# A change to a kernel

A Trainium2 kernel in raw Bass. Each change is traced through the code before it is run; then its result is given, and at the end why.

## The inputs

From the reference program:

~~~python
D_MODEL = 1024
BATCH = 1
SEQ = 128
DEPTH = 2
DEC_BATCH = 1
DEC_SEQ = 1024
PAST_LEN = 256
GRID_W = 64
HG_HEADS = 4
HG_DK = 64
HG_DV = 64
HG_QK = HG_HEADS * HG_DK
HG_W = HG_HEADS * HG_DV
DA_HEADS = 4
DA_DQK = 64
DA_DV = 2 * DA_DQK
DA_QK = 2 * DA_HEADS * DA_DQK
DA_W = DA_HEADS * DA_DV
HY_W = D_MODEL - HG_W - DA_W
HY_ORDER = 2
HY_SHORT = 3
HY_POS_EMB = 33
HY_HIDDEN = 64
HY_SHORT_DECAY_PCT = 0.3
HY_LONG_DECAY_PCT = 1.5
HY_TARGET = 1e-2
N_EXPERTS = 16
EC_CAPACITY_FACTOR = 2
D_FF_EXPERT = 1024
N_MOD = 6
CHUNK = 32
Q_BLOCK = 128
ROPE_BASE = 10000.0
NORM_EPS = 1e-6
IN_SIZES = (HG_QK, HG_QK, HG_QK, HG_W, HG_W, DA_QK, DA_QK, DA_W, (HY_ORDER + 1) * HY_W)
D_IN = 3 * HG_QK + 2 * HG_W + 2 * DA_QK + DA_W + (HY_ORDER + 1) * HY_W
kernel_name = 'hybrid_diffusion_step'
F32 = jnp.float32
~~~

The reference program's inputs, by name, type and shape:

~~~text
x_prompt: float32 [1, 128, 1024]
x_sample: float32 [1, 1024, 1024]
c: float32 [1, 1024]
cache_diff_k: float32 [1, 2, 4, 2, 256, 64]
cache_diff_v: float32 [1, 2, 4, 256, 128]
state_hgrn: float32 [1, 2, 2, 4, 64, 64]
c_ctx: float32 [1024]
norm_g: float32 [2, 2, 1024]
final_norm_g: float32 [1024]
w_mod: float32 [2, 1024, 6144]
b_mod: float32 [2, 6144]
w_in: float32 [2, 1024, 3584]
w_out: float32 [2, 1024, 1024]
hgrn_lb_logits: float32 [2, 2, 256]
hgrn_norm_g: float32 [2, 64]
diff_lambda: float32 [2, 4, 64]
diff_subln_g: float32 [2, 128]
hy_conv_w: float32 [2, 3, 768]
hy_conv_b: float32 [2, 768]
hy_filt_w1: float32 [2, 33, 64]
hy_filt_b1: float32 [2, 64]
hy_filt_w2: float32 [2, 64, 64]
hy_filt_b2: float32 [2, 64]
hy_filt_w3: float32 [2, 64, 1024]
hy_filt_freq: float32 [2, 2, 64]
hy_skip: float32 [2, 2, 256]
w_router: float32 [2, 1024, 16]
w_gate: float32 [2, 16, 1024, 1024]
w_up: float32 [2, 16, 1024, 1024]
w_down: float32 [2, 16, 1024, 1024]
~~~

## The kernel

This version passes the check below. Parts that the changes do not touch are left out, as marked.

~~~python
import math
from contextlib import ExitStack, contextmanager
import numpy as np
import concourse.bass as bass
from concourse import mybir
F32 = mybir.dt.float32
U32 = mybir.dt.uint32
I32 = mybir.dt.int32
ALU = mybir.AluOpType
ACT = mybir.ActivationFunctionType
AX = mybir.AxisListType
P = 128
D = 1024
KD = D // P
LAT, CTX = 1024, 128
TOK = LAT + CTX
NT = TOK // P
LT = LAT // P
# ... lines 19 to 23 left out
DQ = 64
DV = 128
HYW = 256
HID = 64
POS = 33
E = 16
E2 = 32 + E
CAP_L, CAP_P = 2 * LAT // E, 2 * CTX // E
CAP = CAP_L + CAP_P
FF = 1024
EPS = 1e-6
LEVELS = [64, 32, 16, 8, 4, 2, 1]
TC = 384
LAM_INIT = [0.8 - 0.6 * math.exp(-0.3 * l) for l in range(DEPTH)]
class Count:
    def __init__(self, sem):
        self.sem, self.n = sem, 0
    def done(self, ins):
        self.n += 1
        ins.then_inc(self.sem, 1)
        return self.n
    def then_wait(self, engine, ins):
        self.done(ins)
        engine.wait_ge(self.sem, self.n)
# ... lines 48 to 55 left out
def stage(nc, m, *names):
    with ExitStack() as ctx:
        sems = {n: ctx.enter_context(nc.semaphore(f"{n}_{m.turn % 2}")) for n in names if n[:3] != "sw_"}
        sems.update({n: m.sw_sems[n] for n in names if n[:3] == "sw_"})
        soft = [n for n in names if n[:3] == "sw_"]
        clear(nc, m.used)
        m.held.close()
        with nc.Block(no_gpsimd_drain=not soft) as block:
            yield block, sems
        if soft:
            nc.gpsimd.dma_reset()
            nc.all_engine_barrier()
        m.used = [s.num for s in sems.values()]
        m.turn += 1
        m.held = ctx.pop_all()
# ... lines 71 to 74 left out
    for slot, b in enumerate(W_ORDER):
# ... lines 76 to 80 left out
PIECES = projection_pieces()
# ... lines 82 to 85 left out
def project_and_recur(nc, m, l):
# ... lines 87 to 126 left out
    with stage(nc, m, *HG_NAMES, *PR_NAMES, *AT_NAMES) as (block, s):
        @block.sync
        def _(sp):
# ... lines 130 to 135 left out
            for d in range(2):
                for ct in range(2):
                    for hh in range(2):
                        r, cols = slice(hh * DQ, (hh + 1) * DQ), slice(hh * DQ, (hh + 1) * DQ)
                        sp.dma_start(m.S[d][r, ct, 0 if d == 0 else LT - 1, cols], m.d["state"][l, d, ct, r, :])\
                            .then_inc(s["state_loaded"], 16)
            def load_w(slot):
                if slot < len(W_ORDER):
                    sp.wait_ge(s["done"], end_of(W_ORDER[slot - 2]))
                    sp.dma_start(m.Wr[:, slot % 2], w_in_block(m, l, slot)).then_inc(s[f"w_loaded{slot % 2}"], 16)
# ... lines 146 to 211 left out
        def _(pe):
            order = iter(range(len(PIECES)))
            def piece():
                p = next(order)
                slot, b, jj, q = PIECES[p]
                if slot >= 2:
                    pe.wait_ge(s[f"w_loaded{slot % 2}"], 16 * (slot // 2))
# ... lines 219 to 228 left out
                last.then_inc(s["done"], 1)
            def turn_keys(i):
# ... lines 231 to 233 left out
                src = (m.E if i < 2 else m.X)[:, i % 2]
# ... lines 235 to 326 left out
        def _(act):
            c = Count(s["act_step"])
            order = iter(range(len(PIECES)))
            def evict():
                p = next(order)
                slot, b, jj, q = PIECES[p]
                act.wait_ge(s["done"], p + 1)
                at, cols = (6 + p % 2) * 512, slice(q * TC, (q + 1) * TC)
                func, scale = ACT.Copy, 1.0
# ... lines 336 to 353 left out
                else:
                    if b == 5 and jj == 0 and q == 0:
                        act.wait_ge(s["s_stored"], 128)
                    out, scale = m.aqk[:, (b - 5) * 2 + jj, cols], DQ ** -0.5 if b < 7 else 1.0
                width = 256 if b in TOK_BLOCKS else TC
                nc.scalar.activation(out, m.ps[:, at:at + width], func, scale=scale).then_inc(s["taken"], 1)
                return p + 1
            def softplus(i, out, first):
# ... lines 362 to 364 left out
                nc.scalar.activation(T2[i], T2[i], ACT.Ln, bias=1.0).then_inc(s[out], 1)
            act.wait_ge(s["dve_small"], 2)
            nc.scalar.activation(lb[:, 12:16], lb[:, 12:16], ACT.Exp, scale=-1.0).then_inc(s["act_small"], 1)
            act.wait_ge(s["act_small"], 1)
            nc.scalar.activation(lb[:, 12:16], lb[:, 12:16], ACT.Ln, bias=1.0).then_inc(s["act_small"], 1)
# ... lines 370 to 378 left out
            for i in range(4):
                act.wait_ge(s["logsig"], i + 1)
                nc.scalar.activation(T2[i], T1[i], ACT.Abs, bias=lb[:, 32 + i:33 + i]).then_inc(s["diff"], 1)
# ... lines 382 to 391 left out
            for i in range(4):
                act.wait_ge(s["act_step"], c.n - 3 + i)
                nc.scalar.activation(T2[i], T2[i], ACT.Ln, bias=1.0).then_inc(s["softplus_d"], 1)
# ... lines 395 to 398 left out
            def take(i):
                act.wait_ge(s["transposed"], i + 1)
                nc.scalar.activation(m.ke_t[:, :, i, :],
                                     m.ps[:, (i % 2) * 1536:(i % 2) * 1536 + TOK].rearrange("p (c n) -> p c n", n=P),
                                     ACT.Copy).then_inc(s["keys_taken"], 1)
# ... lines 404 to 481 left out
        def _(dve):
# ... lines 483 to 581 left out
            def place(n):
# ... lines 583 to 592 left out
                half = (1 if d == 0 else 0) if lev < len(LEVELS) else lev - len(LEVELS)
# ... lines 594 to 652 left out
def conv_weights(m, j, both=False):
# ... lines 654 to 658 left out
def attention(nc, m, l):
# ... lines 660 to 668 left out
    def rounds(qt):
# ... lines 670 to 675 left out
    banks = [m.ps[:, 1024 * g:1024 * (g + 1)].rearrange("p (mp x) -> p mp x", mp=2)[:, :, 0:b - a]
             for g, (a, b) in enumerate(GROUPS)]
    SHORT_AT = {4: (0, 0), 8: (0, 1), 12: (0, 2), 16: (1, 0), 20: (1, 1), 24: (1, 2)}
    with stage(nc, m, "spectra_loaded", "z_loaded0", "z_loaded1", "z_loaded2", "centred", "tapped", "scores0", "scores1", "scores2", "step", "peak", "probs0", "probs1", "probs2", "ratio", "combined",
# ... lines 680 to 691 left out
        def _(pe):
# ... lines 693 to 704 left out
            def turn(n, r):
# ... lines 706 to 716 left out
                last.then_inc(s["turned"], 1)
# ... lines 718 to 748 left out
        def _(dve):
# ... lines 750 to 766 left out
            def combine(n):
# ... lines 768 to 782 left out
            def short(j, step):
                z, o = m.z[j], m.hv[j]
                if step == 0:
# ... lines 786 to 788 left out
                    last.then_inc(s["centred"], 1)
                    return
                spans = [(a, b, w) for a, b, w, _ in conv_weights(m, j, True)]
                if step == 1:
                    dve.wait_ge(s["centred"], j + 1)
# ... lines 794 to 809 left out
        def _(act):
            def probs(n, g):
                if n >= (n_late if g else NJ):
                    return
                if g == 0:
                    act.wait_ge(s["peak"], n + 1)
                    if n >= 2:
                        act.wait_ge(s["turned"], first_round[n - 1])
                a, b = GROUPS[g] if n < n_late else (0, CTX)
                for mp in range(2):
                    nc.scalar.activation(m.prob[:, n % 2, mp, a:b], banks[g][:, mp, 0:b - a], ACT.Exp,
                                         bias=m.nmax[:, n, mp:mp + 1], accum_out=m.sums[:, n, mp, g:g + 1])\
                        .then_inc(s[f"probs{g}"], 1)
            def take(n, r):
# ... lines 824 to 826 left out
                act.wait_ge(s["turned"], first_round[n] + r + 1)
                if n >= 2 and r == 0:
                    act.wait_ge(s["valued"], n - 1)
                nc.scalar.activation(m.aT[:, n % 2, js[0]:js[-1] + 1, :].rearrange("p a b -> p (a b)"),
                                     m.ps[:, 3072:3072 + len(js) * P], ACT.Copy).then_inc(s["taken"], 1)
            def out(n):
# ... lines 833 to 836 left out
                nc.scalar.activation(m.o_att[:, qt, h * DV:(h + 1) * DV], m.ps[:, 3584:3584 + DV], ACT.Identity,
                                     scale=m.rsum[:, n, 0:1]).then_inc(s["row_out"], 1)
# ... lines 839 to 843 left out
                probs(n, 2)
                take(n - 1, 1)
                take(n - 1, 2)
                probs(n + 1, 0)
MAGIC = 12582912.0
# ... lines 849 to 871 stand in the diff
    return sum(engine in TAKERS[PAIRS[i][0]] for i in range(q + 1))
def modulate_filter_norm(nc, m, l):
    NBUF, PC = 3, 512
    HB = NMOD * D // PC
    G = KD // 4
    HT = TOK // 2
    GATE_BLOCKS = (4, 5)
    GATE = PAIRS.index(("gate", 0, 0))
    LAST_OF = [PAIRS.index(("early", 0, ft)) for ft in range(2)]
    def banks(q):
        n = q - (q > GATE)
        return 2048 if q == GATE else (n % 2) * 1024
    def slot(t):
        return 3 if t == LT else (t + 1) % 3
    def x_loads(t):
        return 1 if t == LT else t // 3 + 1
    TURNED = {b: i + 1 for i, b in enumerate(x for x in range(HB) if x not in GATE_BLOCKS)}
    with stage(nc, m, *(f"w_loaded{b}" for b in range(NBUF)), "w_used", "rows_kept", "turned", "mod_kept", "mod_shaped", "step",
               "cond_ready", "mod_small", "small_loaded", "pos_loaded", "decay_loaded", "w3_folded", "biased", "hidden",
               "argued", "reduced", "sine", "taps_done", "taps", "absolute", "magnitude", "added", "edge_rows",
               "table", "unit0", "unit1", "unit2", "unit3", "unit8", "spectrum", "taken_dve", "taken_act", "fold_step", "folded",
               "gate_bias", "gate_rows", "stored", "x_loaded0", "x_loaded1", "x_loaded2", "x_loaded3", "squared", "mean", "root",
               "inverse", "row_normed", "transposed", "h_ready", "h_ready_act", "next_w") as (block, s):
        def wait_taken(engine, q):
            for who in TAKERS[PAIRS[q][0]]:
                engine.wait_ge(s[f"taken_{who}"], takes_done(who, q))
        @block.sync
        def _(sp):
# ... lines 900 to 918 left out
            for t in range(3):
                sp.dma_start(m.xbuf3[:, slot(t)], m.x_in(l)[t * P:(t + 1) * P, :])\
                    .then_inc(s[f"x_loaded{slot(t)}"], 16)
# ... lines 922 to 937 left out
            wait_taken(sp, PAIRS.index(("ctx", 0, 0)))
# ... lines 939 to 956 left out
        def _(pe):
            def turn(b):
# ... lines 959 to 964 left out
                last.then_inc(s["turned"], 1)
# ... lines 966 to 987 left out
            def taps(p):
                for dd in range(2):
# ... lines 990 to 992 left out
                    if len(TAP_PAIRS[p]) == 1:
                        for half, c0 in ((0, HT - HID), (1, 0)):
                            r = slice(half * HID, (half + 1) * HID)
                            last = nc.tensor.matmul(m.ps[r, dd * 1024:dd * 1024 + 512], m.hy_h[r, c0:c0 + HID], w[r],
                                                    start=True, stop=True)
                    else:
                        for half, t in enumerate(TAP_PAIRS[p]):
                            r, c0 = slice(half * HID, (half + 1) * HID), t * P - half * HT
                            at = dd * 1024 + half * 512
                            last = nc.tensor.matmul(m.ps[:, at:at + 512], m.hy_h[r, c0:c0 + P], w[r], start=True,
                                                    stop=True)
                    last.then_inc(s["taps_done"], 1)
# ... lines 1005 to 1012 stand in the diff
                src = m.xbuf8 if t == LT else m.xbuf3[:, slot(t)]
                for k in range(KD):
                    last = nc.tensor.transpose(m.ps[:, 2048 + k * P:2048 + (k + 1) * P],
                                               src[:, k * P:(k + 1) * P], m.ident[:, :])
# ... lines 1017 to 1028 left out
            for p in range(len(TAP_PAIRS)):
                taps(p)
                if p in (2, 4):
                    modulate(1 + p // 2)
            for q, (kind, part, ft) in enumerate(PAIRS):
                base = banks(q)
                if q < 2:
                    pe.wait_ge(s["taps"], 2 * len(TAP_PAIRS))
                elif q != GATE:
                    wait_taken(pe, max(i for i in range(q) if i != GATE and banks(i) == base))
                if kind in ("late", "early") and part == 0 or kind == "ctx":
                    pe.wait_ge(s["edge_rows"], 1)
                if kind == "ctx":
                    pe.wait_ge(s["table"], 16)
                    for n in range(2):
                        last = nc.tensor.matmul(m.ps[:, base + n * 512:base + (n + 1) * 512], m.ctx_table[:, n, :],
                                                m.fu[:, n, LT, :], start=True, stop=True)
                elif kind == "gate":
                    pe.wait_ge(s["rows_kept"], GATE_BLOCKS[-1] + 1)
                    for i, b in enumerate(GATE_BLOCKS):
                        last = nc.tensor.matmul(m.ps[32 * i:32 * i + E, base:base + 512], m.select_e[:, :],
                                                m.mod_rows[:, b % 2, :], start=True, stop=True)
                elif kind == "sum":
                    pe.wait_ge(s["added"], LT - 1)
                    for g, mag in enumerate((m.mag_sum, m.mag_ctx)):
                        for n in range(4):
                            at = base + 4 * g + n
                            last = nc.tensor.matmul(m.ps[:, at:at + 1], mag[:, n * P:(n + 1) * P], m.ones[:, 0:1],
# ... lines 1057 to 1082 left out
        def _(act):
            def keep(b):
                act.wait_ge(s["w_used"], b + 1)
                if b - 2 in GATE_BLOCKS:
                    act.wait_ge(s["spectrum"], GATE + 1)
                elif b >= 2:
                    act.wait_ge(s["turned"], TURNED[b - 2])
# ... lines 1090 to 1102 left out
            def squares(t):
                n = X_ORDER.index(t)
                act.wait_ge(s[f"x_loaded{slot(t)}"], 16 * x_loads(t))
# ... lines 1106 to 1111 left out
            def shape_h(t):
# ... lines 1113 to 1117 left out
                for k in range(4):
                    last = nc.scalar.activation(m.hT[:, k, t * P:(t + 1) * P], m.ps[:, 2048 + k * P:2048 + (k + 1) * P],
                                                ACT.Identity, bias=m.mod[:, k, g:g + 1],
                                                scale=m.mod[:, KD + k, g:g + 1])
                last.then_inc(s["h_ready_act"], 1)
                if t + 3 < LT:
                    act.wait_ge(s["transposed"], 2 * n + 2)
                    act.dma_start(m.xbuf3[:, slot(t)], m.x_in(l)[(t + 3) * P:(t + 4) * P, :])\
                        .then_inc(s[f"x_loaded{slot(t)}"], 16)
            act.wait_ge(s["biased"], 1)
            for layer in range(2):
                act.wait_ge(s["hidden"], layer + 1)
                nc.scalar.activation(m.hy_a[:, :], m.ps[:, 0:HT], ACT.Identity, bias=m.hy_bf[:, layer:layer + 1],
                                     scale=m.hy_bf[:, 2 + layer:3 + layer]).then_inc(s["argued"], 1)
# ... lines 1132 to 1138 left out
            for q, (kind, part, ft) in enumerate(PAIRS):
                base = banks(q)
                if kind == "late":
                    act.wait_ge(s["spectrum"], q + 1)
                    nc.scalar.activation(m.parts[part][ft][0], m.ps[:, base:base + 1024].rearrange("p (h x) -> p h x", h=2),
                                         ACT.Copy).then_inc(s["taken_act"], 1)
# ... lines 1145 to 1162 left out
        def _(dve):
# ... lines 1164 to 1171 left out
            def modulation(b):
                dve.wait_ge(s["turned"], TURNED[b])
                turned = m.ps[:, 3584:4096].rearrange("p (q j r) -> p q r j", q=PC // P, j=4)
                nc.vector.tensor_reduce(m.mod[:, 4 * b:4 * b + 4, :], turned[:, :, 0:2, :], AX.X, ALU.add)\
                    .then_inc(s["mod_kept"], 1)
            def finish_modulation(j0, j1, norm):
# ... lines 1178 to 1180 left out
                c.then_wait(dve, nc.vector.tensor_tensor(m.mod[:, j0:j1, :], m.mod[:, j0:j1, :],
# ... lines 1182 to 1220 left out
            def rows(t):
# ... lines 1222 to 1247 left out
            def take_early(q, part, ft):
                dve.wait_ge(s["spectrum"], q + 1)
                wait_taken(dve, PAIRS.index(("late", part, ft)))
                base = banks(q)
                even, late = m.ps[:, base:base + 512], m.parts[part][ft][0][:, 0]
                c.then_wait(dve, nc.vector.tensor_tensor(m.parts[part][ft][1][:, 0], even, late, ALU.subtract))
                nc.vector.tensor_tensor(late, even, late, ALU.add).then_inc(s["taken_dve"], 1)
            steps = Count(s["fold_step"])
            def fold(ft):
# ... lines 1257 to 1264 left out
                dve.sem_inc(s["folded"], 1)
            def take_gate(q):
                dve.wait_ge(s["spectrum"], q + 1)
                base = banks(q)
                dve.wait_ge(s["gate_bias"], 16)
                for i in range(2):
                    at = slice(32 * i, 32 * i + 2)
                    nc.vector.tensor_tensor(m.gate_bias[at, :], m.ps[at, base:base + 512], m.gate_bias[at, :], ALU.add)\
                        .then_inc(s["gate_rows"], 1)
                dve.wait_ge(s["gate_rows"], 2)
                dve.sem_inc(s["taken_dve"], 1)
            def take_sum(q):
                dve.wait_ge(s["spectrum"], q + 1)
                base = banks(q)
                for g, length in enumerate((LAT, CTX)):
                    at = base + 4 * g
                    c.done(nc.vector.tensor_scalar(m.hy_sum[:, g, :], m.ps[:, at:at + 4], float(length), None, ALU.mult))
                dve.wait_ge(s["step"], c.n)
                scale_conv_weights()
            for q, (kind, part, ft) in enumerate(PAIRS):
                if kind == "early":
                    take_early(q, part, ft)
                elif kind == "gate":
                    take_gate(q)
                elif kind == "sum":
                    take_sum(q)
# ... lines 1291 to 1293 left out
                for what, i in AFTER[q]:
                    if what == "edge":
                        edge_rows()
                    elif what == "abs":
                        magnitude(i)
                    elif what == "norm":
                        rows(i)
                    elif what == "fold":
                        fold(i)
# ... lines 1303 to 1315 left out
def mix_and_norm(nc, m, l):
# ... lines 1317 to 1326 left out
    shift, scale = 3 * KD, 4 * KD
    with stage(nc, m, *(f"unit{p}" for p in range(4)), *(f"inv{p}" for p in range(4)), *(f"z{j}" for j in range(3, 6)),
# ... lines 1329 to 1377 left out
        def _(pe):
# ... lines 1379 to 1430 left out
            def turn(ct):
# ... lines 1432 to 1435 left out
                last.then_inc(s["turned"], 1)
# ... lines 1437 to 1538 left out
        def _(act):
# ... lines 1540 to 1553 left out
            def take(ct):
                act.wait_ge(s["turned"], ct + 1)
# ... lines 1556 to 1559 left out
            def copy_late(n):
# ... lines 1561 to 1563 left out
                nc.scalar.activation(m.late_copy[:, n % 2], late_phases(n % 2), ACT.Copy).then_inc(s["copied"], 1)
# ... lines 1565 to 1595 left out
            nc.scalar.activation(m.hu[:, LT, :], m.ps[:, 7 * 512 + 256:8 * 512], ACT.Copy).then_inc(s["hu_ctx"], 1)
            copy_late(3)
            for g, (h, t0, t1) in enumerate(groups):
                act.wait_ge(s["att_turned"], g + 1)
                at = (g % 2) * 512
                nc.scalar.activation(m.oT[:, 2 + h, t0 * P:t1 * P], m.ps[:, at:at + (t1 - t0) * P], ACT.Copy,
                                     scale=m.sub_gain[:, 0:1]).then_inc(s["att_taken"], 1)
            def shape_h(t):
                g = 0 if t < LT else 1
                act.wait_ge(s["transposed"], 2 * t + 1)
                for k in range(4):
                    at = 2048 + k * P
                    last = nc.scalar.activation(m.hT[:, k, t * P:(t + 1) * P], m.ps[:, at:at + P], ACT.Identity,
                                                bias=m.mod[:, shift + k, g:g + 1], scale=m.mod[:, scale + k, g:g + 1])
# ... lines 1610 to 1634 left out
        def _(dve):
# ... lines 1636 to 1663 left out
            def split(order, ct):
                n = 2 * order + ct
                early = early_phases(ct).rearrange("p (r h x) -> p r h x", r=2, h=2)
                late = m.late_copy[:, ct].rearrange("p (r h x) -> p r h x", r=2, h=2)
# ... lines 1668 to 1675 left out
                nc.vector.tensor_tensor(diffs[:, 1:3], early[:, 1], late[:, 1], ALU.subtract).then_inc(s["split"], 1)
# ... lines 1677 to 1682 left out
            def multiply(order, ct):
                cols = slice(order * HYW + ct * P, order * HYW + (ct + 1) * P)
# ... lines 1685 to 1688 left out
            def combine():
# ... lines 1690 to 1716 left out
            def ctx_products(order):
                cols = slice(order * HYW, (order + 1) * HYW)
# ... lines 1719 to 1724 left out
                q.then_wait(dve, nc.vector.tensor_tensor(t2, u, m.c_f[:, 1, cols].unsqueeze(1).to_broadcast([P, 2, HYW]),
# ... lines 1726 to 1801 left out
                    shape_h(t - 1)
            shape_h(NT - 1)
EXPERT_CHUNKS = (("w_gate", 0), ("w_up", 0), ("w_gate", 1), ("w_up", 1), ("w_down", 0), ("w_down", 1))
def route_and_experts(nc, m, l):
    CH = ("gate0", "up0", "gate1", "up1", "down0", "down1")
# ... lines 1807 to 1815 stand in the diff
        def _(sp):
            sp.dma_start(m.reverse[:, :], m.d["reverse"]).then_inc(s["rev_loaded"], 16)
            sp.dma_start(m.x_p[:, :], m.x_dram[LAT:TOK, :]).then_inc(s["x_ctx_loaded"], 16)
            for e in range(E):
                for c, (name, h) in enumerate(EXPERT_CHUNKS):
# ... lines 1821 to 1828 left out
        def _(pool):
            def gather(e):
                if e >= 2:
                    pool.wait_ge(s["rows_turned"], 2 * (e - 1))
                pool.sem_inc(s["go"], 1)
# ... lines 1834 to 1836 left out
            pool.wait_ge(s["chosen"], 1)
            gather(0)
            for e in range(E):
                if e + 1 < E:
                    gather(e + 1)
                pool.wait_ge(s["out_l"], e + 1)
                pool.sem_inc(s["go"], 1)
                pool.indirect_dma_start(m.x_dram, bass.IndirectOffsetOnAxis(ap=m.idx_l[:, e:e + 1], axis=0),
                                        m.y_l[:, e % 2], None, compute_op=ALU.add)\
                    .then_inc(s["sw_scattered_l"], 16)
# ... lines 1847 to 1868 stand in the diff
                if k >= 2:
                    pe.wait_ge(s["gathered"], k - 1)
                nc.tensor.matmul(m.ps[:, at:at + E * CAP_P], m.xbuf[:, NT - 1, k * P:(k + 1) * P],
                                 m.hot[:, 0], start=True, stop=True).then_inc(s["hot_turned"], 1)
            pe.wait_ge(s["one_hot"], 2)
            for g in range(2):
# ... lines 1875 to 1880 stand in the diff
                if g == 0:
# ... lines 1882 to 1887 stand in the diff
                    last = nc.tensor.transpose(m.ps[:, 3072 + k * P:3072 + (k + 1) * P],
                                               m.rows_l[:, e % 2, k * P:(k + 1) * P], m.ident[:, :])
                last.then_inc(s["rows_turned"], 1)
            for g in range(2):
                turn_rows(0, g)
            for e in range(E):
                pe.wait_ge(s["x_ready"], e + 1)
                for h in range(2):
                    pe.wait_ge(s[f"w_gate{h}"], (e + 1) * 16)
                    pe.wait_ge(s[f"w_up{h}"], (e + 1) * 16)
                    for q in range(4):
                        n = h * 4 + q
                        if n >= 2:
                            pe.wait_ge(s["hid_ready"], e * 8 + n - 1)
                        elif e:
                            pe.wait_ge(s["hid_ready"], e * 8)
# ... lines 1904 to 1909 stand in the diff
                        last.then_inc(s["gu_done"], 1)
                        if q == 0 and h == 1:
                            pe.wait_ge(s["gu_done"], e * 8 + 4)
                            pe.sem_inc(s["w_gate0_used"], 1)
                            pe.sem_inc(s["w_up0_used"], 1)
# ... lines 1915 to 1917 left out
                for h in range(2):
                    pe.wait_ge(s[f"w_down{h}"], (e + 1) * 16)
                    for q in range(4):
# ... lines 1921 to 1924 left out
                        for k in range(KD):
                            if n == 0 and k == KD - 1:
                                pe.wait_ge(s["hid_ready"], e * 8 + 8)
                            elif n == 0 and k == KD - 2:
                                pe.wait_ge(s["hid_ready"], e * 8 + 7)
# ... lines 1930 to 1932 left out
                        if n == 0:
                            pe.wait_ge(s["gu_done"], e * 8 + 8)
                            pe.sem_inc(s["w_gate1_used"], 1)
                            pe.sem_inc(s["w_up1_used"], 1)
                        if n == 4:
                            pe.wait_ge(s["down_done"], e * 8 + 4)
                            pe.sem_inc(s["w_down0_used"], 1)
                turn_rows(e + 1, 1)
                pe.wait_ge(s["down_done"], e * 8 + 8)
                pe.sem_inc(s["w_down1_used"], 1)
                pe.wait_ge(s["y_ready"], e * 8 + 8)
                for k in range(KD):
                    last = nc.tensor.transpose(m.ps[:, 2048 + k * P:2048 + (k + 1) * P], m.yT[:, k, 0:CAP_L],
                                               m.ident[:, :])
                last.then_inc(s["y_turned"], 1)
            pe.wait_ge(s["out_l"], E)
            for g in range(2):
                for k in range(KD):
                    last = nc.tensor.transpose(m.ps[:, g * D + k * P:g * D + (k + 1) * P],
                                               m.yp[:, k, g * P:(g + 1) * P], m.ident[:, :])
                last.then_inc(s["p_turned"], 1)
            pe.wait_ge(s["p_rows"], 2)
            for h in range(2):
                for g in range(2):
                    last = nc.tensor.matmul(m.ps[:, 2048 + h * 512:2048 + (h + 1) * 512], m.combine[:, g, :],
                                            m.p_y[:, g, h * 512:(h + 1) * 512], start=(g == 0), stop=(g == 1))
                last.then_inc(s["p_summed"], 1)
        @block.scalar
        def _(act):
# ... lines 1962 to 1973 stand in the diff
                    if n >= 2:
                        act.wait_ge(s["hid_ready"], e * 8 + n - 1)
                    elif e:
                        act.wait_ge(s["hid_ready"], e * 8)
                    at = (n % 2) * 1024
                    nc.scalar.activation(m.sg[:, n % 2, :], m.ps[:, at:at + CAP], ACT.Silu).then_inc(s["silu"], 1)
                if e:
                    act.wait_ge(s["out_l"], e)
                for n in range(8):
                    act.wait_ge(s["down_done"], e * 8 + n + 1)
                    at = (4 + n % 2) * 512
                    for a, b, g in ((0, CAP_L, 0), (CAP_L, CAP, 1)):
                        last = nc.scalar.activation(m.yT[:, n, a:b], m.ps[:, at + a:at + b], ACT.Copy,
                                                    scale=m.mod[:, 5 * KD + n, g:g + 1])
                    last.then_inc(s["y_ready"], 1)
            act.wait_ge(s["p_turned"], 2)
            nc.scalar.activation(m.p_y[:, 1], m.ps[:, D:2 * D], ACT.Copy).then_inc(s["p_rows"], 1)
        @block.vector
        def _(dve):
            c = Count(s["found"])
            sm = m.small[:, 0:NT]
            lg = m.aff[:, :, :]
            nc.vector.memset(m.affp[:, :, E:32], 0.0)
            c.then_wait(dve, nc.vector.tensor_reduce(sm, lg, AX.X, ALU.max))
            nc.vector.tensor_tensor(m.aff[:, :, :], lg, sm.unsqueeze(2).to_broadcast([P, NT, E]), ALU.subtract)\
                .then_inc(s["centred"], 1)
            dve.wait_ge(s["exps"], 1)
# ... lines 2001 to 2035 stand in the diff
            c.done(nc.vector.tensor_tensor(m.gate_l[:, 0:E], m.sel[:, 0, 0:E], late_v, ALU.max))
            c.done(nc.vector.tensor_tensor(m.late[:, :], m.sel[:, 0, 0:E], late_v, ALU.is_lt))
# ... lines 2038 to 2057 stand in the diff
                                                       m.ps[:, 3072 + k * P:3072 + (k + 1) * P],
                                                       m.mod[:, 4 * KD + k, 0:1], m.mod[:, 3 * KD + k, 0:1],
                                                       ALU.mult, ALU.add)
                last.then_inc(s["x_ready"], 1)
            shape_x(0)
            for e in range(E):
                for n in range(8):
                    dve.wait_ge(s["silu"], e * 8 + n + 1)
                    at = (n % 2) * 1024 + 512
                    nc.vector.tensor_tensor(m.hid[:, n, :], m.sg[:, n % 2, :], m.ps[:, at:at + CAP], ALU.mult)\
                        .then_inc(s["hid_ready"], 1)
                shape_x(e + 1)
                dve.wait_ge(s["y_turned"], e + 1)
                nc.vector.tensor_copy(m.yp[:, :, e * CAP_P:(e + 1) * CAP_P], m.yT[:, :, CAP_L:CAP])
# ... lines 2072 to 2127 left out
def build(nc, d, outs):
# ... lines 2129 to 2131 left out
    m.used, m.held, m.turn = [], ExitStack(), 0
    with ExitStack() as ctx:
        def sb(name, shape, dt=F32):
            return ctx.enter_context(nc.sbuf_tensor(name, shape, dt))
        m.ps = ctx.enter_context(nc.psum_tensor("ps", [P, 8 * 512], F32))
        m.ident = sb("ident", [P, P])
        m.ones = sb("ones", [P, P])
        m.cond = sb("cond", [P, KD, 2])
        m.select = sb("select_sb", [P, 2])
        m.mod = sb("mod", [P, NMOD * KD, 2])
        rows = sb("row_stats", [P, 4, NT])
# ... lines 2143 to 2168 left out
        m.S = [view(31780, 2, NT, P), view(34084, 2, NT, P)]
        m.X = view(36388, 2, TOK)
        m.E = view(38692, 2, TOK)
# ... lines 2172 to 2178 left out
        m.hsq, m.gate = view(22528, NT, 256), view(24832, NT, 256)
# ... lines 2180 to 2205 left out
        m.row_number = sb("row_number_sb", [P, 1])
# ... lines 2207 to 2224 left out
        m.aff = view(22912, NT, E)
        m.x_p = view(0, D)
        m.aff_t = view(9488, TOK)
        m.affp = view(12288, LT // 2 + 1, E2)
        m.reverse = view(12544, P)
        m.sel = view(12672, 2, E2)
        m.late = view(12768, E).bitcast(U32)
        m.topv, m.topf = view(10640, CAP), view(10784, CAP)
        m.topi = view(10928, CAP).bitcast(U32)
# ... lines 2234 to 2236 left out
        m.xp = view(14336, KD, E * CAP_P)
        m.y_l = view(16512, 2, D)
        m.yp = view(18560, KD, E * CAP_P)
        m.xe, m.hid = view(20608, 2, KD, CAP), view(22912, KD, CAP)
        m.sg = view(24064, 2, CAP)
        m.combine, m.yT = view(49152, 2, P), view(49408, KD, CAP)
        m.hot, m.spread = view(50560, 2, E * CAP_P), view(51072, 2, E * CAP_P)
# ... lines 2244 to 2275 left out
        m.sw_sems = {n: ctx.enter_context(nc.semaphore(n)) for n in
# ... lines 2277 to 2288 left out
def prologue(nc, m):
    with stage(nc, m, "loaded") as (block, s):
        @block.sync
        def _(sp):
            sp.dma_start(m.cond[:, :, :], m.d["cond"]).then_inc(s["loaded"], 16)
            sp.dma_start(m.row_number[:, :], m.d["row_number"]).then_inc(s["loaded"], 16)
            sp.dma_start(m.ident[:, :], m.d["ident"]).then_inc(s["loaded"], 16)
# ... lines 2296 to 2313 left out
    for half in range(2):
# ... lines 2315 to 2346 left out
    for half in range(2):
# ... lines 2348 to 2391 left out
def kernel(**inputs):
# ... lines 2393 to 2396 left out
    ins = {n: nc.dram_tensor("in_" + n, a.shape, mybir.dt.from_np(a.dtype), kind="ExternalInput").ap()
# ... lines 2398 to 2403 left out
~~~

## The check

Each version is built for the chip and then run in the instruction-level simulator with its race detector on. The run must end, and the outputs must be finite and agree with the reference within bounds. A version can fail by a data race, a semaphore race, a deadlock, NaN or inf, wrong values, a read of memory that it has not written, or a refusal by the build. The simulator fills memory that was never written with NaN and refuses most reads of bytes that still belong to an earlier tile. The race detector takes semaphore waits and drains, with what follows from them, as order. Queue order serves between TensorE's matmuls and transposes, except in the row-tile case below; on another engine it does not order a compute instruction's write after an earlier compute instruction's read, whatever the distance. It also counts as data races, when nothing orders them, two engines on one PSUM bank and 32-partition quadrant, reads included; two matmuls from different row tiles of one tiling mode into one bank and quadrant; and two Pool instructions in which different Q7 cores both read or both write the same 16 partitions, the cores being counted from each operand's start partition. A wait on an engine's compute instruction covers its earlier compute instructions. Most reads of SBUF or PSUM bytes last written under another tensor's name are refused, padding included.

## Change 1, to the kernel above

~~~diff
--- before.py
+++ after.py
@@ -849,23 +849,23 @@
 TWO_PI_HI = 6.28125
 TWO_PI_LO = 2 * math.pi - 6.28125
 PI_BELOW = 3.1415925
-PAIRS = [("late", 1, 0), ("early", 1, 0), ("late", 0, 0), ("early", 0, 0), ("gate", 0, 0),
-         ("late", 1, 1), ("early", 1, 1), ("late", 0, 1), ("early", 0, 1), ("ctx", 0, 0), ("sum", 0, 0)]
+PAIRS = [("late", 1, 0), ("early", 1, 0), ("late", 0, 0), ("early", 0, 0), ("gate", 0, 0), ("sum", 0, 0),
+         ("late", 1, 1), ("early", 1, 1), ("late", 0, 1), ("early", 0, 1), ("ctx", 0, 0)]
 TAKERS = {"late": ("act",), "early": ("act", "dve"), "ctx": ("act",), "gate": ("dve",), "sum": ("dve",)}
 TAP_PAIRS = ((4,), (0, 5), (1, 6), (2, 7), (3, 8))
 MAG_ORDER = [0, 8, 4, 5, 6, 7, 1, 2, 3]
-X_ORDER = [0, 1, 2, 8, 3, 4, 5, 6, 7]
-AFTER = {0: [("abs", 4), ("abs", 5), ("abs", 6)],
-         1: [("edge", 0), ("mod", 4), ("abs", 7), ("abs", 1), ("abs", 2), ("abs", 3)],
+X_ORDER = [0, 1, 2, 3, 8, 4, 5, 6, 7]
+AFTER = {0: [("edge", 0), ("abs", 4), ("abs", 5), ("abs", 6)],
+         1: [("mod", 4), ("abs", 7), ("abs", 1), ("abs", 2), ("abs", 3)],
          2: [("mod", 5), ("norm", 0)],
-         3: [("norm", 1)],
-         4: [("mod", 6), ("x", 0), ("fold", 0), ("norm", 2)],
-         5: [("x", 1), ("mod", 7), ("norm", 8)],
-         6: [("x", 2), ("norm", 3), ("x", 8), ("mod", 8)],
-         7: [("x", 3), ("norm", 4), ("mod", 9), ("norm", 5)],
-         8: [("x", 4), ("fold", 1), ("mod", 10), ("norm", 6)],
-         9: [("x", 5), ("norm", 7), ("x", 6)],
-         10: [("x", 7), ("mod", 11), ("turn", 11)]}
+         3: [("x", 0), ("norm", 1)],
+         4: [("x", 1), ("mod", 6), ("norm", 2)],
+         5: [("x", 2), ("fold", 0), ("norm", 3)],
+         6: [("mod", 7), ("x", 3), ("norm", 8)],
+         7: [("x", 8), ("mod", 8), ("norm", 4)],
+         8: [("x", 4), ("mod", 9), ("norm", 5)],
+         9: [("fold", 1), ("x", 5), ("mod", 10), ("norm", 6)],
+         10: [("x", 6), ("norm", 7), ("mod", 11), ("x", 7), ("turn", 11)]}
 def mag_slot(i):
     return i if i < 2 else (i + 1) % 2
 def takes_done(engine, q):
@@ -1005,8 +1005,6 @@
             def turn_x(t):
                 n = X_ORDER.index(t)
                 pe.wait_ge(s["row_normed"], n + 1)
-                if n == 0:
-                    wait_taken(pe, GATE)
                 if n:
                     pe.wait_ge(s["h_ready"], n)
                     pe.wait_ge(s["h_ready_act"], n)
@@ -1807,9 +1805,9 @@
     HK = KD // 2
     RL, RP = CAP_L // 8, CAP_P // 8
     names = [f"w_{c}" for c in CH] + [f"w_{c}_used" for c in CH]
-    with stage(nc, m, "centred", "exps", "aff", "turned", "aff_t", "found", "cast", "rev_loaded", "sel_turned", "sel_kept",
+    with stage(nc, m, "centred", "exps", "aff", "turned", "aff_t", "found", "cast", "ctx_spread", "ctx_placed", "rev_loaded", "sel_turned", "sel_kept",
                "sel_reversed", "spread", "one_hot", "hot_turned", "gathered", "chosen", "combine_kept",
-               *names, "go", "sw_rows_l0", "sw_rows_l1", "rows_turned", "x_ready", "gu_done", "silu", "hid_ready",
+               *names, "go", "sw_rows_l0", "sw_rows_l1", "rows_turned", "x_ready", "x_ready_act", "gu_done", "silu", "hid_ready",
                "down_done", "y_ready", "y_turned", "out_l", "sw_scattered_l", "p_turned", "p_rows", "p_summed", "p_out",
                "p_stored", "x_ctx_loaded") as (block, s):
         @block.sync
@@ -1847,22 +1845,18 @@
                 pool.wait_ge(s["sw_scattered_l"], e * 16 + 16)
         @block.tensor
         def _(pe):
+            pe.wait_ge(s["aff"], 1)
+            nc.tensor.transpose(m.ps[0:E, 1024:1024 + P], m.affp[:, LT // 2, 0:E], m.ident[:, :]).then_inc(s["turned"], 1)
             pe.wait_ge(s["aff"], 3)
             for t in range(LT // 2):
                 last = nc.tensor.transpose(m.ps[0:E2, 512 + t * P:512 + (t + 1) * P], m.affp[:, t, :], m.ident[:, :])
-            last = nc.tensor.transpose(m.ps[0:E, 1024:1024 + P], m.affp[:, LT // 2, 0:E], m.ident[:, :])
             last.then_inc(s["turned"], 1)
-            pe.wait_ge(s["cast"], 3)
-            for n, src in enumerate((m.topv, m.topf)):
-                nc.tensor.matmul(m.ps[:, 2560 + n * 256:2560 + (n + 1) * 256], m.ones[0:E, :], m.spread[0:E, n],
-                                 start=True, stop=True)
-                last = nc.tensor.transpose(m.ps[:, 2048 + n * E2:2048 + (n + 1) * E2], src[0:E2, 0:CAP_L],
-                                           m.ident[0:E2, 0:E2])
-            last.then_inc(s["sel_turned"], 1)
-            pe.wait_ge(s["rev_loaded"], 16)
-            pe.wait_ge(s["sel_kept"], 1)
-            nc.tensor.matmul(m.ps[:, 3584:3584 + 2 * E], m.reverse[:, :], m.sel[:, :, 32:E2], start=True, stop=True)\
-                .then_inc(s["sel_reversed"], 1)
+            pe.wait_ge(s["ctx_spread"], 2)
+            for n in range(2):
+                last = nc.tensor.matmul(m.ps[:, 2560 + n * 256:2560 + (n + 1) * 256], m.ones[0:E, :], m.spread[0:E, n],
+                                        start=True, stop=True)
+            last.then_inc(s["ctx_placed"], 1)
+            pe.wait_ge(s["aff_t"], 2)
             pe.wait_ge(s["one_hot"], 1)
             for k in range(KD):
                 at = (k % 2) * 512
@@ -1875,6 +1869,15 @@
                 last = nc.tensor.transpose(m.ps[:, 3072 + g * P:3072 + (g + 1) * P], m.hot[:, 1, g * P:(g + 1) * P],
                                            m.ident[:, :])
             last.then_inc(s["hot_turned"], 1)
+            pe.wait_ge(s["cast"], 1)
+            for n, src in enumerate((m.topv, m.topf)):
+                last = nc.tensor.transpose(m.ps[:, 2048 + n * E2:2048 + (n + 1) * E2], src[0:E2, 0:CAP_L],
+                                           m.ident[0:E2, 0:E2])
+            last.then_inc(s["sel_turned"], 1)
+            pe.wait_ge(s["rev_loaded"], 16)
+            pe.wait_ge(s["sel_kept"], 1)
+            nc.tensor.matmul(m.ps[:, 3584:3584 + 2 * E], m.reverse[:, :], m.sel[:, :, 32:E2], start=True, stop=True)\
+                .then_inc(s["sel_reversed"], 1)
             def turn_rows(e, g):
                 if e == E:
                     return
@@ -1882,6 +1885,7 @@
                     pe.wait_ge(s[f"sw_rows_l{e % 2}"], 16 * (e // 2 + 1))
                     if e == 0:
                         pe.wait_ge(s["combine_kept"], 1)
+                        pe.wait_ge(s["chosen"], 1)
                     if e:
                         pe.wait_ge(s["x_ready"], e)
                 for k in range(g * HK, (g + 1) * HK):
@@ -1904,6 +1908,8 @@
                         for which in range(2):
                             at = ((n % 2) * 2 + which) * 512
                             for k in range(KD):
+                                if e == 0 and n == 0 and which == 0 and k == HK:
+                                    pe.wait_ge(s["x_ready_act"], 1)
                                 last = nc.tensor.matmul(m.ps[:, at:at + CAP],
                                                         m.wbuf[:, 2 * h + which, k, q * P:(q + 1) * P],
                                                         m.xe[:, e % 2, k, :], start=(k == 0), stop=(k == KD - 1))
@@ -1962,12 +1968,27 @@
             act.wait_ge(s["centred"], 1)
             nc.scalar.activation(m.aff[:, :, :], m.aff[:, :, :], ACT.Exp).then_inc(s["exps"], 1)
             act.wait_ge(s["turned"], 1)
-            nc.scalar.activation(m.aff_t[0:E2, 0:LAT // 2], m.ps[0:E2, 512:1024], ACT.Copy).then_inc(s["aff_t"], 1)
             nc.scalar.activation(m.aff_t[0:E, LAT // 2:LAT // 2 + P], m.ps[0:E, 1024:1024 + P], ACT.Copy)\
                 .then_inc(s["aff_t"], 1)
+            act.wait_ge(s["turned"], 2)
+            nc.scalar.activation(m.aff_t[0:E2, 0:LAT // 2], m.ps[0:E2, 512:1024], ACT.Copy).then_inc(s["aff_t"], 1)
+            for k in range(KD):
+                act.wait_ge(s["hot_turned"], k + 1)
+                nc.scalar.activation(m.xp[:, k, 0:E * CAP_P], m.ps[:, (k % 2) * 512:(k % 2) * 512 + E * CAP_P],
+                                     ACT.Identity, bias=m.mod[:, 3 * KD + k, 1:2], scale=m.mod[:, 4 * KD + k, 1:2])\
+                    .then_inc(s["gathered"], 1)
+            act.wait_ge(s["hot_turned"], KD + 1)
+            nc.scalar.activation(m.combine.rearrange("p g t -> p (g t)"), m.ps[:, 3072:3328], ACT.Copy)\
+                .then_inc(s["combine_kept"], 1)
             act.wait_ge(s["sel_turned"], 1)
             nc.scalar.activation(m.sel.rearrange("p n e -> p (n e)"), m.ps[:, 2048:2048 + 2 * E2], ACT.Copy)\
                 .then_inc(s["sel_kept"], 1)
+            act.wait_ge(s["rows_turned"], 2)
+            for k in range(HK, KD):
+                last = nc.scalar.activation(m.xe[:, 0, k, 0:CAP_L], m.ps[:, 3072 + k * P:3072 + (k + 1) * P],
+                                            ACT.Identity, bias=m.mod[:, 3 * KD + k, 0:1],
+                                            scale=m.mod[:, 4 * KD + k, 0:1])
+            last.then_inc(s["x_ready_act"], 1)
             for e in range(E):
                 for n in range(8):
                     act.wait_ge(s["gu_done"], e * 8 + n + 1)
@@ -2001,35 +2022,42 @@
             c.then_wait(dve, nc.vector.tensor_reduce(sm, m.aff[:, :, :], AX.X, ALU.add))
             c.then_wait(dve, nc.vector.reciprocal(sm, sm))
             half = LT // 2
-            for cols, out in ((slice(0, half), m.affp[:, 0:half, 0:E]), (slice(half, LT), m.affp[:, 0:half, 32:E2]),
-                              (slice(LT, NT), m.affp[:, half:half + 1, 0:E])):
+            for cols, out in ((slice(LT, NT), m.affp[:, half:half + 1, 0:E]), (slice(0, half), m.affp[:, 0:half, 0:E]),
+                              (slice(half, LT), m.affp[:, 0:half, 32:E2])):
                 n = cols.stop - cols.start
                 nc.vector.tensor_tensor(out, m.aff[:, cols, :], sm[:, cols].unsqueeze(2).to_broadcast([P, n, E]),
                                         ALU.mult).then_inc(s["aff"], 1)
-            dve.wait_ge(s["aff_t"], 2)
-            for rows, a, b, r0, rounds in ((E2, 0, LAT // 2, 0, RL), (E, LAT // 2, LAT // 2 + P, CAP_L, RP)):
-                v = m.aff_t[0:rows, a:b]
-                for r in range(rounds):
-                    best = m.topv[0:rows, r0 + 8 * r:r0 + 8 * (r + 1)]
-                    c.then_wait(dve, nc.vector.max(best, v))
-                    c.done(nc.vector.max_index(m.topi[0:rows, r0 + 8 * r:r0 + 8 * (r + 1)], best, v))
-                    dve.wait_ge(s["found"], c.n)
-                    c.then_wait(dve, nc.vector.match_replace(v, best, v, -1.0))
-            nc.vector.tensor_copy(m.topf[0:E2, 0:CAP_L], m.topi[0:E2, 0:CAP_L]).then_inc(s["spread"], 1)
+            def best_of(rows, a, b, slot):
+                v, at = m.aff_t[0:rows, a:b], slice(slot, slot + 8)
+                best = m.topv[0:rows, at]
+                c.then_wait(dve, nc.vector.max(best, v))
+                c.done(nc.vector.max_index(m.topi[0:rows, at], best, v))
+                dve.wait_ge(s["found"], c.n)
+                c.then_wait(dve, nc.vector.match_replace(v, best, v, -1.0))
+            dve.wait_ge(s["aff_t"], 1)
+            for n in range(RP):
+                best_of(E, LAT // 2, LAT // 2 + P, CAP_L + 8 * n)
             nc.vector.tensor_copy(m.topf[0:E, CAP_L:CAP], m.topi[0:E, CAP_L:CAP]).then_inc(s["spread"], 1)
-            dve.wait_ge(s["spread"], 2)
-            nc.vector.tensor_scalar(m.topf[32:E2, 0:CAP_L], m.topf[32:E2, 0:CAP_L], float(LAT // 2), None, ALU.add)\
-                .then_inc(s["cast"], 1)
+            dve.wait_ge(s["spread"], 1)
             for n, src in enumerate((m.topv, m.topf)):
                 nc.vector.tensor_tensor(m.spread[0:E, n].rearrange("p (e c) -> p e c", c=CAP_P),
                                         src[0:E, CAP_L:CAP].unsqueeze(1).to_broadcast([E, E, CAP_P]),
                                         m.ident[0:E, 0:E].unsqueeze(2).to_broadcast([E, E, CAP_P]), ALU.mult)\
-                    .then_inc(s["cast"], 1)
-            dve.wait_ge(s["sel_turned"], 1)
-            nc.vector.tensor_scalar(m.hot[:, 0], m.ps[:, 2816:3072], m.row_number[:, 0:1], None, ALU.is_equal)\
-                .then_inc(s["one_hot"], 1)
-            dve.wait_ge(s["one_hot"], 1)
-            nc.vector.tensor_tensor(m.hot[:, 1], m.ps[:, 2560:2816], m.hot[:, 0], ALU.mult).then_inc(s["one_hot"], 1)
+                    .then_inc(s["ctx_spread"], 1)
+            dve.wait_ge(s["aff_t"], 2)
+            for n in range(RL):
+                best_of(E2, 0, LAT // 2, 8 * n)
+                if n == 1:
+                    dve.wait_ge(s["ctx_placed"], 1)
+                    nc.vector.tensor_scalar(m.hot[:, 0], m.ps[:, 2816:3072], m.row_number[:, 0:1], None, ALU.is_equal)\
+                        .then_inc(s["one_hot"], 1)
+                    dve.wait_ge(s["one_hot"], 1)
+                    nc.vector.tensor_tensor(m.hot[:, 1], m.ps[:, 2560:2816], m.hot[:, 0], ALU.mult)\
+                        .then_inc(s["one_hot"], 1)
+            nc.vector.tensor_copy(m.topf[0:E2, 0:CAP_L], m.topi[0:E2, 0:CAP_L]).then_inc(s["spread"], 1)
+            dve.wait_ge(s["spread"], 2)
+            nc.vector.tensor_scalar(m.topf[32:E2, 0:CAP_L], m.topf[32:E2, 0:CAP_L], float(LAT // 2), None, ALU.add)\
+                .then_inc(s["cast"], 1)
             dve.wait_ge(s["sel_kept"], 1)
             dve.wait_ge(s["sel_reversed"], 1)
             late_v, late_i = m.ps[:, 3584:3584 + E], m.ps[:, 3584 + E:3584 + 2 * E]
@@ -2038,20 +2066,15 @@
             dve.wait_ge(s["found"], c.n)
             c.then_wait(dve, nc.vector.copy_predicated(m.sel[:, 1, 0:E], m.late[:, :], late_i))
             nc.vector.tensor_copy(m.idx_l[:, 0:E], m.sel[:, 1, 0:E]).then_inc(s["chosen"], 1)
-            for k in range(KD):
-                dve.wait_ge(s["hot_turned"], k + 1)
-                nc.vector.tensor_scalar(m.xp[:, k, 0:E * CAP_P], m.ps[:, (k % 2) * 512:(k % 2) * 512 + E * CAP_P],
-                                        m.mod[:, 4 * KD + k, 1:2], m.mod[:, 3 * KD + k, 1:2], ALU.mult, ALU.add)\
-                    .then_inc(s["gathered"], 1)
-            dve.wait_ge(s["hot_turned"], KD + 1)
-            nc.vector.tensor_copy(m.combine.rearrange("p g t -> p (g t)"), m.ps[:, 3072:3328])\
-                .then_inc(s["combine_kept"], 1)
             def shape_x(e):
                 if e == E:
                     return
-                for g in range(2):
+                if e == 0:
+                    dve.wait_ge(s["gathered"], KD)
+                    nc.vector.tensor_copy(m.xe[:, 0, :, CAP_L:CAP], m.xp[:, :, 0:CAP_P])
+                for g in range(2 if e else 1):
                     dve.wait_ge(s["rows_turned"], 2 * e + g + 1)
-                    if g == 0:
+                    if g == 0 and e:
                         nc.vector.tensor_copy(m.xe[:, e % 2, :, CAP_L:CAP], m.xp[:, :, e * CAP_P:(e + 1) * CAP_P])
                     for k in range(g * HK, (g + 1) * HK):
                         last = nc.vector.tensor_scalar(m.xe[:, e % 2, k, 0:CAP_L],
~~~

### Trace

1. The hunks in order.
- Tables: "sum" moves from q=10 to q=5 in `PAIRS`; `X_ORDER` puts 3 before 8; `AFTER` is re-dealt. Touches `banks(q)`, `taken_*`, `spectrum`, `edge_rows`, `added`, `folded`, the x slots.
- `turn_x`: `wait_taken(pe, GATE)` at n==0 is removed. Touches PSUM 2048:3072 (banks 4, 5) and `taken_dve`.
- Router stage: new semaphores `ctx_spread`, `ctx_placed`, `x_ready_act`.
- Router PE: context transpose first, spread matmuls on `ctx_spread`, selection transposes moved after the hot block. Banks 1, 2, 4, 5, 7.
- `turn_rows(0, 0)` also waits `chosen`; the first expert matmul at k==HK waits `x_ready_act`.
- Router ACT: takes over the `m.xp` and `m.combine` copies and half of `m.xe` for e=0.
- Router DVE: context top-k first, one-hot inside round n==1, `shape_x(0)` halved.

2. New numbering: q0 late(1,0), q1 early(1,0), q2 late(0,0), q3 early(0,0), q4 gate, q5 sum, q6 late(1,1), q7 early(1,1), q8 late(0,1), q9 early(0,1), q10 ctx. GATE=4. `banks`: q0..q3 give 0, 1024, 0, 1024; q4 gives 2048; q5..q10 give 0, 1024, 0, 1024, 0, 1024. The PE wait `max(i for i in range(q) if i != GATE and banks(i) == base)` gives q5→2, q6→3, q7→5, q10→8. It is computed from the table, so reuse of banks 0 to 3 stays guarded.

3. Who touches bank 4 (columns 2048:2560)? The gate matmuls write `m.ps[32 * i:32 * i + E, base:base + 512]` with base 2048: partitions 0:16 and 32:48, quadrants 0 and 1. `take_gate` reads `m.ps[at, base:base + 512]` on DVE. `turn_x` writes `m.ps[:, 2048 + k * P:2048 + (k + 1) * P]`, all partitions, k=0..3 in bank 4; `shape_h` reads it on ACT, and a DVE half signals `h_ready`. The gate step on PE has only `pe.wait_ge(s["rows_kept"], GATE_BLOCKS[-1] + 1)`; the `elif q != GATE` line skips the bank wait.

4. Old order: gate at q4, then ("x", 0) in AFTER[4] behind `wait_taken(pe, GATE)`. New order: ("x", 0) stands in AFTER[3], ("x", 1) in AFTER[4]. The PE lines that run `AFTER` are left out; the printed DVE loop runs `AFTER[q]` after pair q, and the table's name says the same for PE. The PE stream is then: q3, turn_x(0), gate matmuls (q4), turn_x(1), q5. With the removed wait kept, turn_x(0) would have waited for a gate not yet issued, so the removal avoids a deadlock, but nothing replaces it.

5. Do the gate matmuls overwrite turn_x(0) before it is read? turn_x(0) fills banks 4 and 5 and signals `transposed`. ACT `shape_h(0)` reads `m.ps[:, 2048 + k * P:...]`, k=0..3, and increments `h_ready_act` to 1. PE waits on `h_ready_act` only in `turn_x` for n≥1, which comes after the gate. The gate waits `rows_kept` ≥ 6, the keep of block 5. ("mod", 5) is in AFTER[2], so keep(5) precedes `shape_h(0)` (AFTER[3]) on ACT if ACT follows the table; that wait covers earlier ACT instructions only. PE write and ACT read of bank 4, quadrants 0 and 1, the same bytes, have no order. The Trainium skill, PSUM — Partial Sum Buffer, states that a TensorE write against a ScalarE read in one bank and quadrant is a collision. This is a data race.

6. Does turn_x(1) wait for `take_gate`? It waits `row_normed` ≥ 2, `h_ready` ≥ 1, `h_ready_act` ≥ 1. rows(1) runs in DVE's AFTER[3], before `take_gate(4)`. `h_ready` 1 comes from DVE's shaping of x tile 0; those lines are left out, and by the table it also falls in AFTER[3]. No printed wait reaches `taken_dve` for q4 or `gate_rows`. The transposes into bank 4 are unordered with DVE's read of the gate rows: a second race on the printed lines.

7. Could a deadlock come first? PE turn_x(0) needs rows(0), DVE AFTER[2], which follows take_early(1) and needs `spectrum` 2, already issued. The gate needs keep(5), which waits `turned` ≥ TURNED[3] and `w_used` 6, from AFTER[2]. "edge" moves to AFTER[0], earlier than its first waiter q2. "sum" at q5 waits `added` ≥ 7; all abs steps lie in AFTER[0] and AFTER[1]. No cycle shows before q4. The waits inside `edge_rows` are left out.

8. x loads: slots are slot(0)=1, slot(1)=2, slot(2)=0, slot(3)=1, slot(8)=3. Tile 3 is loaded in `shape_h(0)` (AFTER[3]) and normed in AFTER[5]; tile 4 in `shape_h(1)`, normed in AFTER[7]; tile 7 in `shape_h(4)` (AFTER[8]), normed in AFTER[10]. Norm order 0,1,2,3,8,4,5,6,7 equals the new `X_ORDER`, so the counts `n + 1` agree. fold(1) follows q9, the last ft=1 pair.

9. Router, briefly. `aff` counts 1 (context), 2, 3 match `wait_ge(aff, 1)` and `wait_ge(aff, 3)`. `turned` 1 releases the bank 2 copy, 2 the bank 1 copy; ACT reads bank 2 while PE writes bank 1, no clash. The hot matmuls write banks 0 and 1; `pe.wait_ge(s["aff_t"], 2)` covers ACT's read of bank 1. Bank 5 is read by DVE after `ctx_placed`. The selection transposes write 2048:2144 (bank 4) after `cast`, incremented once now, wait 1. `spread` goes 1 then 2 with matching waits.

10. Bank 7: `sel_reversed` writes 3584; DVE reads it before `chosen`; `turn_rows(0, ·)` writes 3072:4096 after `combine_kept` and `chosen`. For e=0, DVE reads bank 6 (k 0..3), ACT bank 7 (k 4..7) after `rows_turned` 2. The next `turn_rows(1, 1)` follows the PE wait on `x_ready_act`. `m.xp` is written by ACT and read by DVE after `gathered` ≥ 8. ACT `Identity` with pointer bias and scale computes scale·x + bias, matching mult by `4 * KD + k` and add of `3 * KD + k`. The router part holds on the printed lines.

11. Weighing. The earliest fault lies in `modulate_filter_norm` of layer 0: the gate matmuls write bank 4 between turn_x(0) and its ACT read with only `rows_kept` as a wait (step 5), and turn_x(1) then overwrites the gate rows without an order to `take_gate` (step 6). Both are missing orders on every schedule, met before any output is compared, so they rank above wrong values. The uncertainty is the left-out code that runs `AFTER` on PE and ACT. The forecast is a data race on PSUM bank 4.

Verdict before the run: it fails with a data race (chance of passing: 7 in 100).

### Result

The version failed with a data race.

~~~text
PsumBankConflict: PSUM bank conflict (core 0): Activation READ(ps) and the earlier PE WRITE(ps) both use PSUM bank 4, partitions 0-31, and nothing orders them: the earlier instruction is PE instruction #125 and engine Activation is only synchronized with PE instructions through #120.
Prior Instruction I-345 :  PE Matmult wait:S[rows_kept_1]>=6 out=[dt.float32@ps_set+2048:[[4096, 16], [1, 512]]] in=[dt.float32@arena_set+37120:[[52400, 128], [1, 512]], dt.float32@select_e_sb_set:[[16, 128], [1, 16]]] start_tensor_calc=True stop_tensor_calc=True tile_size=(128, 32) tile_position=(0, 0) 
Current Instruction I-639 : ACT Activation wait:S[transposed_1]>=1 out=[dt.float32@arena_set:[[52400, 128], [1, 128]]] in=[dt.float32@ps_set+2048:[[4096, 128], [1, 128]], dt.float32@mod_set:[[96, 128], [1, 1]], dt.float32@mod_set+16:[[96, 128], [1, 1]], 0] func=ActivationFunctionType.Identity 
~~~

## Trying a fix

Steps 5 and 6 of the trace found this fault. The message's PE #125 is the first gate matmul, behind `rows_kept_1` >= 6; the Activation, known to be synchronized with PE only through #120, is `shape_h(0)` at `ps_set+2048`, behind `transposed_1` >= 1. Both directions of the bank 4 reuse need a wait.

~~~diff
--- before.py
+++ after.py
@@ -1006,4 +1006,6 @@
                 n = X_ORDER.index(t)
                 pe.wait_ge(s["row_normed"], n + 1)
+                if n == 1:
+                    wait_taken(pe, GATE)
                 if n:
                     pe.wait_ge(s["h_ready"], n)
@@ -1044,4 +1046,5 @@
                 elif kind == "gate":
                     pe.wait_ge(s["rows_kept"], GATE_BLOCKS[-1] + 1)
+                    pe.wait_ge(s["h_ready_act"], 1)
                     for i, b in enumerate(GATE_BLOCKS):
                         last = nc.tensor.matmul(m.ps[32 * i:32 * i + E, base:base + 512], m.select_e[:, :],
~~~

The gate now waits for ACT's read of tile 0, and `turn_x(1)` waits for `taken_dve` 3, the gate's take, so bank 4 passes in order both ways. Neither wait looks circular, since `shape_h(0)` stands in `AFTER[3]` and `take_gate` before `AFTER[4]`. The main risk was hidden before: q7 now waits for the sum's take, `taken_dve` 4, and no printed line of `take_sum` increments that semaphore. A left-out line may; otherwise a deadlock follows. Chance of passing: 57 in 100.

The patched version deadlocked.

~~~text
DeadlockException: Deadlock detected!
simulate(): machine quiescent with 34 timeline(s) still parked — deadlock:
  core 0 I-1057: parked on SemWait { wait: SyncWait { sync_type: semaphore, id: 96, ant_name: Some("barrier_Pool_Activation_PE_DVE_SP_gather"), wait_mode: sem_ge_imm, wait_value: Some(4), wait_reg: None }, receive_overhead_ns: 8 }
  core 0 I-123: parked on SemWait { wait: SyncWait { sync_type: semaphore, id: 107, ant_name: Some("w_used_1"), wait_mode: sem_ge_imm, wait_value: Some(9), wait_reg: None }, receive_overhead_ns: 0 }
  core 0 I-426: parked on DeviceAcquire { device: Engine { engine: PE, component: WAIT_STAGE }, role: OTHER, parts: DeviceParts { mask: 65535, mode: 0 } }
  core 0 I-426: parked on SemWait { wait: SyncWait { sync_type: semaphore, id: 137, ant_name: Some("taken_dve_1"), wait_mode: sem_ge_imm, wait_value: Some(4), wait_reg: None }, receive_overhead_ns: 29 }
[cut]
~~~

### A second try, on top of the first

The bank 4 conflict no longer shows; the forecast's risk does. PE I-426 waits for `taken_dve_1` >= 4. `takes_done("dve", q)` counts early q1, early q3, gate q4 and sum q5, so 4 belongs to q5: it is the wait of q7, which reuses base 0 last used by q5. `take_early` and `take_gate` supply three increments, but `take_sum` has none printed, and likely none in the left-out lines, since q7's own take cannot precede its matmuls. The change moved "sum" from last place, where no pair waited for its take, to q5. The other entries fit: `w_used_1` >= 9 needs block 8, whose step stands in `AFTER[7]`. The message is cut before any DVE entry. The repair must signal after both PSUM reads of `take_sum` have completed, which its wait on `step` establishes.

~~~diff
--- before.py
+++ after.py
@@ -1282,4 +1282,5 @@
                     c.done(nc.vector.tensor_scalar(m.hy_sum[:, g, :], m.ps[:, at:at + 4], float(length), None, ALU.mult))
                 dve.wait_ge(s["step"], c.n)
+                dve.sem_inc(s["taken_dve"], 1)
                 scale_conv_weights()
             for q, (kind, part, ft) in enumerate(PAIRS):
~~~

The sum now gives `taken_dve` its fourth count after its PSUM reads are complete, so q7 may reuse base 0, and the later early takes bring 5 and 6 as `takes_done` expects. The semaphore increment follows a wait that covers the earlier takes, so their order is fixed. What remains is anything the deadlock hid: the left-out body of `scale_conv_weights` now running earlier, later tile counts and the changed router stage. The traced counts there agree, which favours a pass. Chance of passing: 77 in 100.

The patched version passed the check.

The pass agrees with the second try's guess about left-out lines: no other take of the sum counts in `taken_dve`. The patched version was not run on a chip. The patch cures both faults: the only overlap that the wait at the gate takes away from bank 4 is the one that raced. The `n == 1` wait, which no run tested alone, and the count 1 fit only a table with one tile before the gate.

## Why change 1 failed

The rule comes from the message and agrees with the Trainium skill, PSUM — Partial Sum Buffer: accesses of two engines to one bank and quadrant must be ordered by a wait. Where they meet in time, the chip raises a collision error and a read can return wrong data. Before the change the gate came first, and `wait_taken(pe, GATE)` held `turn_x(0)` until `take_gate` had finished. A chip would be harmed too, since the gate rows can also replace x tile 0 before ACT reads it (not run).

The second run adds a rule for counters: every step that a computed count includes has to supply its increment before the waiter needs it.

The trace in hindsight. Step 5 decided it and named the reported pair. Step 2 is right that the reuse of banks 0 to 3 stays guarded, but it did not check that the guard can be met: the printed `take_sum` did not increment `taken_dve`, yet `takes_done("dve", 5)` is 4. The first try's run deadlocked there, and the added increment cleared it. Step 7 went no further than the `added` wait of q5 and missed this. Steps 4 to 7 rested on left-out `AFTER` code; the first message bears out that PE runs `turn_x(0)` before the gate matmuls, as step 4 says. The second race of step 6 was never reported; the patched version orders that pair with the wait at n == 1.

To carry over. When a schedule table swaps the order of two users of one PSUM bank, check that the user now coming second waits for the readers of the first. When a formerly last step moves forward, check that it increments the counter that later steps wait on.
